# A change to a kernel

A Trainium2 kernel in Tile for eight cores. Each change is traced through the code before it is run; then its result is given, and at the end why.

## The inputs

From the reference program:

~~~python
D_MODEL = 2048
BATCH = 1
SEQ = 512
DEPTH = 1
GRID_W = 64
CTX_LEN = 256
D_MIX = D_MODEL
D_S5 = D_MIX // 2
D_CONV = D_MIX - D_S5
S5_GROUP = 16
S5_GROUPS = D_S5 // S5_GROUP
S5_STATE = 64
N_DIR = 2
CONV_WIDTH = 3
D_IN = 2 * D_S5 + 4 * D_CONV
DEEPNORM_ALPHA = (2.0 * DEPTH) ** 0.25
DEEPNORM_BETA = (8.0 * DEPTH) ** -0.25
LN_EPS = 1e-6
DT_MIN = 1e-3
DT_MAX = 1e-1
kernel_name = 'hybrid_s5_shortconv_deepnorm_dit'
_drawn_inputs = setup_float32
def setup_float32(seed: int = 0) -> dict:
    key = jax.random.key(0)
    ks = jax.random.split(key, 24)
    f32 = jnp.float32
    def nrm(k, shape, s):
        return s * jax.random.normal(k, shape, f32)
    s5_a = (DEPTH, N_DIR, S5_GROUPS, S5_STATE)
    s5_b = (DEPTH, N_DIR, S5_GROUPS, S5_STATE, S5_GROUP)
    s5_c = (DEPTH, N_DIR, S5_GROUPS, S5_GROUP, S5_STATE)
    n_idx = jnp.arange(S5_STATE, dtype=f32)
    return {
        'x': nrm(ks[0], (BATCH, SEQ, D_MODEL), 1.0),
        'c': nrm(ks[1], (BATCH, D_MODEL), 1.0),
        'ctx': nrm(ks[2], (BATCH, CTX_LEN, D_MODEL), 1.0),
        'c_ctx': nrm(ks[3], (D_MODEL,), 1.0),
        'w_ada': nrm(ks[4], (DEPTH, D_MODEL, 3 * D_MODEL), 0.5 * D_MODEL ** -0.5),
        'b_ada': nrm(ks[5], (DEPTH, 3 * D_MODEL), 0.02),
        'w_in': nrm(ks[6], (DEPTH, D_MODEL, D_IN), D_MODEL ** -0.5),
        's5_a_re': -0.5 + nrm(ks[7], s5_a, 0.01),
        's5_a_im': math.pi * n_idx + nrm(ks[8], s5_a, 0.01),
        's5_log_dt': jax.random.uniform(ks[9], (DEPTH, N_DIR, S5_GROUPS), f32,
                                        math.log(DT_MIN), math.log(DT_MAX)),
        's5_b_re': nrm(ks[10], s5_b, (2 * S5_GROUP) ** -0.5),
        's5_b_im': nrm(ks[11], s5_b, (2 * S5_GROUP) ** -0.5),
        's5_c_re': nrm(ks[12], s5_c, S5_STATE ** -0.5),
        's5_c_im': nrm(ks[13], s5_c, S5_STATE ** -0.5),
        's5_d': nrm(ks[14], (DEPTH, D_S5), 1.0),
        'w_glu': nrm(ks[15], (DEPTH, D_S5, D_S5), D_S5 ** -0.5),
        'b_glu': nrm(ks[16], (DEPTH, D_S5), 0.02),
        'conv_w': nrm(ks[17], (DEPTH, CONV_WIDTH, D_CONV), CONV_WIDTH ** -0.5),
        'conv_b': nrm(ks[18], (DEPTH, D_CONV), 0.02),
        'w_out': nrm(ks[19], (DEPTH, D_MIX, D_MODEL), DEEPNORM_BETA * D_MIX ** -0.5),
        'ln_g': 1.0 + nrm(ks[20], (DEPTH, D_MODEL), 0.02),
        'ln_b': nrm(ks[21], (DEPTH, D_MODEL), 0.02),
    }
def setup_float32(seed=0):
    import zlib
    import numpy as np
    out = dict(_drawn_inputs(seed))
    spreads = {}
    factors = {'ctx': 64.0,
     'c_ctx': 64.0,
     'b_ada': 6.986,
     's5_a_re': 64.0,
     's5_a_im': 64.0,
     's5_log_dt': 64.0,
     's5_b_re': 64.0,
     's5_b_im': 64.0,
     's5_c_re': 64.0,
     's5_c_im': 64.0,
     'w_glu': 6.407,
     'b_glu': 64.0,
     'conv_b': 32.255,
     'ln_g': 8.265,
     'ln_b': 7.949}
    for name, (base, spread) in spreads.items():
        noise = np.random.default_rng([zlib.crc32(name.encode()), seed]).standard_normal(out[name].shape)
        drawn = base * np.exp(spread * noise) if base else spread * noise
        out[name] = __import__('jax').numpy.asarray(drawn.astype(out[name].dtype))
    for name, factor in factors.items():
        out[name] = (out[name] * factor).astype(out[name].dtype)
    return out
def setup_inputs():
    return {k: jnp.asarray(v).astype(jnp.bfloat16) for k, v in setup_float32(0).items()}
~~~

## The kernel

This version passes the check below.

~~~python
import math
from concourse import mybir
import concourse.bass as bass
from concourse.masks import make_identity
from concourse.libnrt import (
    PhysicalAddress,
    get_dma_mask_from_physical,
    logical_to_physical_core_id,
)
from concourse.kernels.custom_comms.operand import DstId, remote_transfer
BF = mybir.dt.bfloat16
F32 = mybir.dt.float32
ALU = mybir.AluOpType
AF = mybir.ActivationFunctionType
AX = mybir.AxisListType
GROUPS = [list(range(8))]
ALPHA = 2.0 ** 0.25
EPS = 1e-6
MAGIC = 12582912.0
TWO_PI = 6.2831850
SH8 = ("core_a", "core_b", "hbm")
def input_shard_spec():
    return {
        "ctx": (None, SH8, None),
        "s5_a_re": (None, None, SH8, None),
        "s5_a_im": (None, None, SH8, None),
        "s5_log_dt": (None, None, SH8),
        "s5_b_re": (None, None, SH8, None, None),
        "s5_b_im": (None, None, SH8, None, None),
        "s5_c_re": (None, None, SH8, None, None),
        "s5_c_im": (None, None, SH8, None, None),
        "s5_d": (None, SH8),
        "w_glu": (None, None, SH8),
        "b_glu": (None, SH8),
        "conv_w": (None, None, SH8),
        "conv_b": (None, SH8),
        "w_out": (None, None, SH8),
        "ln_g": (None, SH8),
        "ln_b": (None, SH8),
    }
def kernel(tc, ins, outs):
    nc = tc.nc
    with (
        nc.allow_low_precision(reason="bf16 activations"),
        nc.allow_non_contiguous_dma(reason="parameter layouts"),
        tc.sbuf_pool(name="sb", bufs=1) as sb,
        tc.psum_pool(name="pm", bufs=2) as pm,
        tc.psum_pool(name="pb", bufs=1) as pb,
    ):
        _body(tc, nc, ins, outs[0], sb, pm, pb)
def _sync_dep(tc, later, earlier, why):
    tc.add_manual_dep(
        later.ins,
        earlier.ins.name,
        mybir.DependencyInfo(mybir.DependencyClass.Sync, mybir.DependencyReason.DATA),
        reason=why,
    )
def _body(tc, nc, ins, out, sb, pm, pb):
    def st(shape, dt, name, tag=None):
        return sb.tile(shape, dt, name=name, tag=tag or name)
    xg = [st([128, 8, 4, 96], BF, f"xg{i}") for i in range(4)]
    mall = st([128, 8, 4, 2], F32, "mall")
    Gall = st([128, 8, 512], BF, "Gall")
    Ocv = [st([128, 8, 256], BF, f"Ocv{i}") for i in range(2)]
    Os5 = [st([128, 8, 256], BF, f"Os5{i}") for i in range(2)]
    vall = [st([128, 8, 6], F32, f"vall{i}") for i in range(4)]
    shared = [t[:] for t in (*xg, mall, Gall, *Ocv, *Os5, *vall)]
    E = mybir.EngineType
    with (
        tc.collective(replica_groups=GROUPS, shared_outs=shared, sems=20) as cc,
        tc.manual_schedule(engines={E.PE, E.Activation, E.DVE, E.Pool, E.SP}),
    ):
        _inner(tc, nc, ins, out, sb, pm, pb, st, cc, xg, mall, Gall, Ocv, Os5, vall)
def _inner(tc, nc, ins, out, sb, pm, pb, st, cc, xg, mall, Gall, Ocv, Os5, vall):
    V, S, G, T = nc.vector, nc.scalar, nc.gpsimd, nc.tensor
    free = list(cc.sems)
    oall = [t[:].rearrange("p r k n -> p (r k n)")[:, 0:2048].rearrange("p (r c) -> p r c", r=8) for t in xg]
    HALVES = (slice(0, 8), slice(8, 16))
    NP = 9
    def bank(tag, shape, dt, name):
        return pb.tile(shape, dt, name=name, tag=tag)
    def tt(eng, out_, a, b, op):
        return eng.tensor_tensor(out_, a, b, op)
    def allgather(dst, src, pattern):
        recv = free.pop(0)
        inc = cc.remote_dma_broadcast_einops(dst, src, remote_sem=recv, repeat=pattern)
        trig = cc.triggers[-1]
        cc.wait_inc(recv, inc, acquire=[dst])
        return trig
    def send_to_first(parts):
        slots = [free.pop(0) for _ in parts]
        for arm in tc.SwitchCoreId([mybir.EngineType.Pool], n=256):
            first = arm.logical - arm.logical % 8
            def phys(r):
                return logical_to_physical_core_id(first + r, arm.node_id_4, trn_type="TRN2")
            me, rank, dst = arm.pa.phys, arm.logical % 8, phys(0)
            pa = PhysicalAddress.from_phys(dst)
            arrivals = sum(bin(get_dma_mask_from_physical(phys(r), dst)).count("1") for r in range(1, 8))
            for (n, pr), slot in zip(parts, slots):
                if rank != 0:
                    cc.remote_dma_fused([
                        remote_transfer(
                            dst_ids=[DstId(rid=pa.rid, pnc=pa.pnc)],
                            dma_engine_mask=get_dma_mask_from_physical(me, dst),
                            remote_sem=slot.sem, src=oall[n][pr, 0, :], dst=oall[n][pr, rank, :],
                        )
                    ])
                else:
                    cc.wait_inc(slot, arrivals, acquire=[oall[n][pr]])
    xs = st([96, 2048], BF, "xs")
    prow = st([22, 128], BF, "prow")
    ldt = st([8, 2], BF, "ldt")
    rows = st([32, 128], BF, "rows")
    barow = st([4, 128], BF, "barow")
    btr = st([16, 2, 64, 16], BF, "btr")
    cn = st([128, 2, 2, 64], BF, "cn")
    dcol = st([128, 1], BF, "dcol")
    wg = st([128, 8, 128], BF, "wg")
    wa = [st([128, 16, 256], BF, f"wa{s}") for s in range(2)]
    wu = st([128, 16, 128], BF, "w_u")
    wav = ins["w_ada"][0].rearrange("(k p) (s r c) -> p s k r c", p=128, s=3, r=8)
    w_in = ins["w_in"][0].rearrange("(k p) (s r c) -> p s k r c", p=128, s=6, r=8)
    bav = ins["b_ada"][0].rearrange("(s r b p) -> s r b p", s=3, r=8, b=2)
    xr = ins["x"][0].rearrange("(r t) d -> r t d", r=8)
    nc.sync.dma_start(out=xs[0:32, :], in_=ins["ctx"][0])
    nc.scalar.dma_start(out=prow[0:8, :], in_=ins["s5_a_re"][0].rearrange("d (a b) p -> (d a) (b p)", b=2))
    nc.scalar.dma_start(out=prow[8:16, :], in_=ins["s5_a_im"][0].rearrange("d (a b) p -> (d a) (b p)", b=2))
    nc.scalar.dma_start(out=rows[0:16, :], in_=ins["c"][0].rearrange("(k p) -> k p", p=128))
    nc.scalar.dma_start(out=rows[16:32, :], in_=ins["c_ctx"][:].rearrange("(k p) -> k p", p=128))
    G.dma_start(out=ldt[:], in_=ins["s5_log_dt"][0].rearrange("d (a b) -> (d a) b", b=2))
    pid = nc.sync.partition_id()
    def slab_part(t, s, ks):
        return nc.sync.dma_start(
            out=t[:, ks, :], in_=w_in[:, s, ks, bass.ds(pid, 1), :].rearrange("p k r c -> p k (r c)")
        )
    def ada_part(s, dst, ks):
        return nc.sync.dma_start(
            out=dst[:, ks, :], in_=wav[:, s, ks, bass.ds(pid, 1), :].rearrange("p k r c -> p k (r c)")
        )
    slabs = {"zs": st([128, 16, 128], BF, "w_zs")}
    QUARTERS = [slice(4 * i, 4 * i + 4) for i in range(4)]
    nc.sync.dma_start(out=xs[32:96, :], in_=xr[bass.ds(pid, 1), :, :].rearrange("r t d -> (r t) d"))
    ada_part(0, wa[0], slice(0, 16))
    for s in range(2):
        nc.sync.dma_start(out=barow[2 * s : 2 * s + 2, :], in_=bav[s, bass.ds(pid, 1)].rearrange("r b p -> (r b) p"))
    for ks in HALVES:
        ada_part(1, wa[1], ks)
    slab_part(wu, 0, QUARTERS[0])
    for ri, nm in enumerate(("s5_c_re", "s5_c_im")):
        nc.sync.dma_start(out=cn[:, :, ri, :], in_=ins[nm][0].rearrange("d g h p -> (g h) d p"))
    for ri, nm in enumerate(("s5_b_re", "s5_b_im")):
        nc.sync.dma_start(out=btr[8 * ri : 8 * ri + 8], in_=ins[nm][0].rearrange("d (a b) p h -> (d a) b p h", b=2))
    warm = st([1, 1], F32, "warm")
    ident = st([128, 128], BF, "ident")
    make_identity(nc, ident[:])
    ramp = st([128, 96], F32, "ramp")
    G.iota(ramp[:], pattern=[[1, 96]], base=0, channel_multiplier=0,
           allow_small_or_imprecise_dtypes=True)
    mhalf = st([128, 4], F32, "mhalf")
    G.memset(mhalf[:], -0.5)
    qpi = st([128, 1], F32, "qpi")
    G.memset(qpi[:], 1.5707962)
    epsc = st([128, 1], F32, "epsc")
    G.memset(epsc[:], EPS)
    S.activation(warm[:], mhalf[0:1, 0:1], AF.Exp)
    pidx = st([128, 1], mybir.dt.int32, "pidx")
    G.iota(pidx[:], pattern=[[0, 1]], base=0, channel_multiplier=1)
    G.dma_start(out=dcol[:], in_=ins["s5_d"][0].rearrange("(p o) -> p o", o=1))
    G.dma_start(out=prow[16:19, :], in_=ins["conv_w"][0])
    G.dma_start(out=prow[19:20, :], in_=ins["conv_b"][:])
    G.dma_start(out=prow[20:21, :], in_=ins["b_glu"][:])
    R = st([128, 2, 8, 16, 16], BF, "R")
    Rv = [R[:, ri].rearrange("p (i d a) m h -> p d i a (m h)", i=2, d=2) for ri in range(2)]
    for ri in range(2):
        G.memset(Rv[ri][:, 0, :, :, 128:256], 0.0)
        G.memset(Rv[ri][:, 1, :, :, 0:128], 0.0)
    def uord(ap):
        return ap.rearrange("p (d i a) -> p i d a", d=2, i=2)
    def uview(ap):
        return ap.rearrange("p (i d a) -> p i d a", d=2, i=2)
    ldx = st([8, 2, 64], BF, "ldx")
    scol = st([128, 24], F32, "scol")
    are, aim = scol[:, 0:8], scol[:, 8:16]
    dt_ = st([128, 8], F32, "dt")
    zr = st([128, 8], F32, "zr")
    tau = st([128, 8], F32, "tau")
    rnd = st([128, 8], F32, "rnd")
    tau8 = st([128, 8], F32, "tau8")
    xa = st([128, 2, 8, NP + 1], F32, "xa")
    ya = st([128, 2, 8, NP + 1], F32, "ya")
    ek = st([128, 8, NP], F32, "ek")
    th = st([128, 8], F32, "th")
    sa = st([128, 2, 8, NP + 1], F32, "sa")
    def frac(x, r):
        V.tensor_scalar(r, x, MAGIC, None, ALU.add)
        V.tensor_scalar(r, r, MAGIC, None, ALU.subtract)
        tt(V, x, x, r, ALU.subtract)
    def negfrac(y, x):
        V.tensor_scalar(y, x, MAGIC, None, ALU.add)
        V.scalar_tensor_tensor(y, y, MAGIC, x, ALU.subtract, ALU.subtract)
    perm = st([96, 96], BF, "perm")
    V.tensor_copy(perm[:, 0:32], ident[0:96, 31::-1])
    V.tensor_copy(perm[:, 32:96], ident[0:96, 95:31:-1])
    hmask = st([128, 16], F32, "hmask")
    V.tensor_reduce(hmask[:], ident[:].rearrange("p (g h) -> p h g", h=16), AX.X, ALU.add)
    V.tensor_scalar(pidx[:], pidx[:], 16, 4, ALU.bitwise_and, ALU.logical_shift_right)
    gmask = st([128, 2], F32, "gmask")
    V.tensor_copy(gmask[:, 1:2], pidx[:])
    V.tensor_scalar(gmask[:, 0:1], gmask[:, 1:2], -1.0, 1.0, ALU.mult, ALU.add)
    V.tensor_copy(ldx[:], ldt[:].unsqueeze(2).to_broadcast([8, 2, 64]))
    pps = bank("b0", [128, 24], BF, "pps")
    T.transpose(pps[:, 16:24], ldx[:].rearrange("a b p -> a (b p)"), ident[0:8, 0:8])
    T.transpose(pps[:, 0:16], prow[0:16, :], ident[0:16, 0:16])
    tps = bank("b2", [128, 32], BF, "tps")
    T.transpose(tps[:], rows[:], ident[0:32, 0:32])
    bst = st([96, 4, 6], F32, "bst")
    def row_stats(i):
        V.bn_stats(bst[:, i, :], xs[:, 512 * i : 512 * (i + 1)])
    cT = st([128, 32], F32, "cT")
    cth = st([128, 32], F32, "cth")
    sT = st([128, 16, 2], BF, "sT")
    for x in (2, 0, 1):
        V.tensor_copy(uview(scol[:, 8 * x : 8 * x + 8]), uord(pps[:, 8 * x : 8 * x + 8]))
        if x == 2:
            S.activation(dt_[:], scol[:, 16:24], AF.Exp)
    tt(V, zr[:], are, dt_[:], ALU.mult)
    tt(V, ek[:], zr[:].unsqueeze(2).to_broadcast([128, 8, NP]),
       ramp[:, 0:NP].unsqueeze(1).to_broadcast([128, 8, NP]), ALU.mult)
    S.activation(ek[:], ek[:], AF.Exp)
    S.activation(th[:], zr[:], AF.Tanh, scale=0.5)
    V.scalar_tensor_tensor(tau[:], aim, 1.0 / (2.0 * math.pi), dt_[:], ALU.mult, ALU.mult)
    row_stats(0)
    V.tensor_copy(cT[:], tps[:])
    S.activation(cth[:], cT[:], AF.Tanh, scale=0.5)
    S.activation(warm[:], mhalf[0:1, 0:1], AF.Sin)
    for q in range(1, 4):
        row_stats(q)
    mv = st([96, 2], F32, "mv")
    V.bn_aggr(mv[:], bst[:].rearrange("p a s -> p (a s)"))
    rstd = st([96, 1], F32, "rstd")
    V.tensor_scalar(rstd[:], mv[:, 1:2], EPS, None, ALU.add)
    tt(G, rstd[:], rstd[:], mhalf[0:96, 0:1], ALU.pow)
    V.scalar_tensor_tensor(cth[:], cth[:], 1.0, cT[:], ALU.add, ALU.mult)
    V.tensor_scalar(sT[:].rearrange("p k w -> p w k"), cth[:].rearrange("p (w k) -> p w k", w=2), 0.5, None, ALU.mult)
    frac(tau[:], rnd[:])
    xn = st([96, 2048], BF, "xn")
    nbias = st([96, 1], F32, "nbias")
    V.scalar_tensor_tensor(nbias[:], mv[:, 0:1], -1.0, rstd[:], ALU.mult, ALU.mult)
    V.tensor_scalar(xn[:, 0:1024], xs[:, 0:1024], mv[:, 0:1], rstd[:], ALU.subtract, ALU.mult)
    S.activation(xn[:, 1024:2048], xs[:, 1024:2048], AF.Identity, scale=rstd[:], bias=nbias[:])
    xT = st([128, 16, 96], BF, "xT")
    xtp = [bank(f"b{4 + half}", [128, 8, 96], BF, f"xtp{half}") for half in range(2)]
    bap = bank("b0", [128, 4], BF, "bap")
    mps = [bank(f"b{(3, 2)[b]}", [128, 2, 2], F32, f"mps{b}") for b in range(2)]
    T.transpose(bap[:], barow[:], ident[0:4, 0:4])
    def mods(s, ks):
        for b in range(2):
            for k in range(ks.start, ks.stop):
                T.matmul(mps[b][:, s, :], wa[s][:, k, 128 * b : 128 * b + 128], sT[:, k, :],
                         start=(k == 0), stop=(k == 15))
    mods(0, slice(0, 16))
    for k in range(16):
        T.transpose(xtp[k // 8][:, k % 8, :], xn[:, 128 * k : 128 * k + 128], ident[0:96, 0:96])
    V.tensor_scalar(tau8[:], tau[:], 8.0, None, ALU.mult)
    frac(tau8[:], rnd[:])
    V.tensor_copy(xT[:, 0:8, :], xtp[0][:])
    S.copy(xT[:, 8:16, :], xtp[1][:])
    def share_tokens(i):
        return allgather(xg[i][:].rearrange("p r k n -> p r (k n)"),
                         xT[:, 4 * i : 4 * i + 4, :].rearrange("p k n -> p (k n)"), "R p c -> S p R c")
    trig = [share_tokens(0)]
    xr2 = st([128, 8, 96], F32, "xr2")
    yr = st([128, 8, 96], F32, "yr")
    tt(G, xr2[:], tau8[:].unsqueeze(2).to_broadcast([128, 8, 96]),
       ramp[:].unsqueeze(1).to_broadcast([128, 8, 96]), ALU.mult)
    G.tensor_scalar(yr[:], xr2[:], MAGIC, None, ALU.add)
    tt(V, xa[:, 0, :, 0:NP], tau[:].unsqueeze(2).to_broadcast([128, 8, NP]),
       ramp[:, 0:NP].unsqueeze(1).to_broadcast([128, 8, NP]), ALU.mult)
    V.tensor_scalar(xa[:, 0, :, NP], tau[:], 0.5, None, ALU.mult)
    V.tensor_scalar(xa[:, 1], xa[:, 0], 0.25, None, ALU.add)
    negfrac(ya[:], xa[:])
    S.activation(sa[:], ya[:], AF.Sin, scale=-TWO_PI)
    for ks in HALVES:
        mods(1, ks)
    bacol = st([128, 4], F32, "bacol")
    V.tensor_copy(bacol[:], bap[:])
    V.tensor_scalar(bacol[:, 2:4], bacol[:, 2:4], 1.0, None, ALU.add)
    cz = st([128, 2, 2, 128], BF, "cz")
    cps = bank("b0", [128, 2, 2, 128], BF, "cps")
    cpad = st([128, 2, 2, 4, 2, 16], BF, "cpad")
    cpf = cpad[:].rearrange("p d r a b h -> p d r (a b h)")
    rot = st([128, 2, 8, 96], BF, "rot")
    dec = st([128, 8, 96], F32, "dec")
    mloc = st([128, 4, 2], F32, "mloc")
    for b in range(2):
        mods_done = tt(V, mloc[:].rearrange("p (s b) w -> p b s w", b=2)[:, b], mps[b][:],
                       bacol[:].rearrange("p (s b) -> p b s", b=2)[:, b].unsqueeze(2).to_broadcast([128, 2, 2]), ALU.add)
    allgather(mall[:], mloc[:], "R p b w -> S p R b w")
    trig.append(share_tokens(1))
    for q in (1, 2):
        _sync_dep(tc, slab_part(wu, 0, QUARTERS[q]), mods_done, "leave room for the exchanges")
    P = st([128, 2, 8, NP], F32, "P")
    tt(V, P[:, 0], ek[:], sa[:, 1, :, 0:NP], ALU.mult)
    tt(V, P[:, 1], ek[:], sa[:, 0, :, 0:NP], ALU.mult)
    PW = st([128, 2, 2, 8, 8], BF, "PW")
    Pv = P[:].rearrange("p r (i d a) k -> p d (r i) a k", i=2, d=2)
    PX = [st([128, 16, 8, 16], BF, f"PX{i}") for i in range(2)]
    def order_powers(wv, lo, hi):
        o = PW[:, wv].rearrange("p r (i d a) k -> p d (r i) a k", i=2, d=2)
        V.tensor_copy(o[:, 0], Pv[:, 0, :, :, lo])
        V.tensor_copy(o[:, 1], Pv[:, 1, :, :, hi])
    def widen_powers(wv):
        G.tensor_copy(PX[wv][:].rearrange("p u k h -> p (u k) h"),
                      PW[:, wv].rearrange("p r u k -> p (r u k)").unsqueeze(2).to_broadcast([128, 128, 16]))
    V.tensor_scalar(hmask[:], hmask[:], dcol[:], None, ALU.mult)
    order_powers(0, slice(7, None, -1), slice(0, 8))
    order_powers(1, slice(1, 9), slice(8, 0, -1))
    s2 = sa[:, 0, :, NP]
    x1 = st([128, 8], F32, "x1")
    x2 = st([128, 8], F32, "x2")
    x3 = st([128, 8], F32, "x3")
    xr_ = st([128, 8], F32, "xr_")
    xi_ = P[:, 1, :, 1]
    den = st([128, 8], F32, "den")
    F = st([128, 2, 8], F32, "F")
    chain = [
        lambda: V.scalar_tensor_tensor(x1[:], s2, 2.0, s2, ALU.mult, ALU.mult),
        lambda: V.scalar_tensor_tensor(x2[:], ek[:, :, 1], 1.0, th[:], ALU.add, ALU.mult),
        lambda: V.tensor_scalar(x3[:], x1[:], -1.0, 1.0, ALU.mult, ALU.add),
        lambda: tt(V, x3[:], x3[:], x2[:], ALU.mult),
        lambda: tt(V, xr_[:], x3[:], x1[:], ALU.subtract),
        lambda: tt(V, den[:], are, are, ALU.mult),
        lambda: tt(V, x1[:], aim, aim, ALU.mult),
        lambda: tt(V, den[:], den[:], x1[:], ALU.add),
        lambda: V.reciprocal(den[:], den[:]),
        lambda: tt(V, x1[:], xr_[:], are, ALU.mult),
        lambda: tt(V, x2[:], xi_, aim, ALU.mult),
        lambda: tt(V, x1[:], x1[:], x2[:], ALU.add),
        lambda: tt(V, F[:, 0], x1[:], den[:], ALU.mult),
        lambda: tt(V, x1[:], xi_, are, ALU.mult),
        lambda: tt(V, x2[:], xr_[:], aim, ALU.mult),
        lambda: tt(V, x1[:], x1[:], x2[:], ALU.subtract),
        lambda: tt(V, F[:, 1], x1[:], den[:], ALU.mult),
    ]
    c3 = st([128, 3, 8, 16], BF, "c3")
    c3v = c3[:].rearrange("p r (i d a) h -> p r d i a h", i=2, d=2)
    cpv = cpad[:].rearrange("p d r (i a) b h -> p d r i a b h", i=2)
    def modulate(i):
        for k in range(4 * i, 4 * i + 4):
            r_, kk = k // 2, k % 2
            lat, cxt = xg[i][:, :, k % 4, 32:96], xg[i][:, :, k % 4, 0:32]
            (sc, sh), (scc, shc) = [(mall[:, r_, 2 + kk, w : w + 1], mall[:, r_, kk, w : w + 1]) for w in range(2)]
            if k % 4 < 3:
                done = V.tensor_scalar(lat, lat, sc, sh, ALU.mult, ALU.add)
            else:
                S.activation(lat, lat, AF.Identity, scale=sc, bias=sh)
            if k % 4 == 0:
                S.activation(cxt, cxt, AF.Identity, scale=scc, bias=shc)
            else:
                G.tensor_scalar(cxt, cxt, scc, shc, ALU.mult, ALU.add)
        return done
    ups = [bank(f"b{4 + i}", [128, 4, 12, 8], F32, f"ups{i}") for i in range(2)]
    def u_proj(i):
        for k in range(4 * i, 4 * i + 4):
            for q in range(2):
                T.matmul(ups[q][:].rearrange("p r j t -> p r (j t)"), wu[:, k, :],
                         xg[i][:, 4 * q : 4 * q + 4, k % 4, :], start=(k == 0), stop=(k == 15))
    for b in range(2):
        S.activation(cz[:, :, :, 64 * b : 64 * b + 64], cn[:], AF.Copy, scale=gmask[:, b : b + 1])
    for d in range(2):
        for ri in range(2):
            T.transpose(cps[:, d, ri, :], cz[:, d, ri, :], ident[:])
    btp = bank("b1", [128, 16, 16], BF, "btp")
    btf = btr[:].rearrange("r b p h -> r (b p) h")
    for h in range(16):
        T.transpose(btp[:, h, :], btf[:, :, h], ident[0:16, 0:16])
    S.copy(cpf[:, :, 0, :], cps[:, :, 0, :])
    S.activation(cpf[:, :, 1, :], cps[:, :, 1, :], AF.Copy, scale=-1.0)
    bt = st([128, 2, 8, 16], F32, "bt")
    bto = bt[:].rearrange("p r (i d a) h -> p r d i a h", i=2, d=2)
    bti = btp[:].rearrange("p h (r d i a) -> p r d i a h", r=2, d=2, i=2)
    for ri in range(2):
        for d in range(2):
            S.copy(bto[:, ri, d], bti[:, ri, d])
    done = modulate(0)
    trig.append(share_tokens(2))
    _sync_dep(tc, slab_part(wu, 0, QUARTERS[3]), done, "leave room for the exchanges")
    widen_powers(0)
    for step in chain:
        step()
    u_proj(0)
    modulate(1)
    widen_powers(1)
    trig.append(share_tokens(3))
    for j in range(3):
        for d in range(2):
            tt(G, c3v[:, j, d], cpv[:, d, j % 2, :, :, 0], cpv[:, d, j % 2, :, :, 1], ALU.add)
    u_proj(1)
    V.scalar_tensor_tensor(yr[:], yr[:], MAGIC, xr2[:], ALU.subtract, ALU.subtract)
    pp3 = bank("b0", [128, 22], BF, "pp3")
    T.transpose(pp3[:], prow[:], ident[0:22, 0:22])
    pcol = st([128, 5], F32, "pcol")
    V.tensor_copy(pcol[:], pp3[:, 16:21])
    hbglu = st([128, 1], F32, "hbglu")
    V.tensor_scalar(hbglu[:], pcol[:, 4:5], 0.5, None, ALU.mult)
    Bb = st([128, 3, 8, 16], BF, "Bb")
    t1 = st([128, 2, 8, 16], F32, "t1", "pc")
    t2 = st([128, 2, 8, 16], F32, "t2", "ps")
    tt(V, t1[:], F[:].unsqueeze(3).to_broadcast([128, 2, 8, 16]), bt[:], ALU.mult)
    tt(V, t2[:, 0], F[:, 0].unsqueeze(2).to_broadcast([128, 8, 16]), bt[:, 1], ALU.mult)
    tt(V, t2[:, 1], F[:, 1].unsqueeze(2).to_broadcast([128, 8, 16]), bt[:, 0], ALU.mult)
    tt(V, Bb[:, 0], t1[:, 0], t1[:, 1], ALU.subtract)
    tt(V, Bb[:, 1], t2[:, 0], t2[:, 1], ALU.add)
    V.tensor_copy(Bb[:, 2], Bb[:, 0])
    inflight = [trig[-1]] * 3
    def paced(d):
        _sync_dep(tc, d, inflight[-3], "leave room for the exchanges")
        inflight.append(d)
    def load_slab(nm, s):
        slabs[nm] = st([128, 16, 128], BF, "w_" + nm, {"bg": "xn", "zc": "xs"}.get(nm))
        for ks in HALVES:
            paced(slab_part(slabs[nm], s, ks))
    for ks in (QUARTERS[0], slice(4, 16)):
        paced(slab_part(slabs["zs"], 1, ks))
    load_slab("v", 2)
    load_slab("cg", 4)
    load_slab("zc", 5)
    load_slab("bg", 3)
    paced(nc.sync.dma_start(out=wg[:], in_=ins["w_glu"][0].rearrange("(k p) n -> p k n", p=128)))
    wgate = st([128, 16, 256], BF, "wgate", "wa0")
    bgate = st([128, 2], BF, "bgate")
    wov = ins["w_out"][0].rearrange("(k p) n -> p k n", p=128)
    xres = st([128, 4, 256], BF, "xres")
    paced(nc.sync.dma_start(
        out=xres[:],
        in_=ins["x"][0].rearrange("(n p) (r c) -> p n r c", p=128, r=8)[:, :, bass.ds(pid, 1), :].rearrange("p n r c -> p n (r c)"),
    ))
    for ks in HALVES:
        paced(ada_part(2, wgate, ks))
    paced(nc.sync.dma_start(out=bgate[:], in_=bav[2, bass.ds(pid, 1)].rearrange("r b p -> p (r b)")))
    lng = st([128, 256], BF, "lng")
    lnb = st([128, 256], BF, "lnb")
    wo = st([128, 16, 256], BF, "wo", "R")
    S.activation(rot[:, 0], yr[:], AF.Sin, scale=-TWO_PI)
    S.activation(xr2[:], yr[:], AF.Abs)
    S.activation(rot[:, 1], xr2[:], AF.Sin, scale=-TWO_PI, bias=qpi[:])
    S.activation(warm[:], mhalf[0:1, 0:1], AF.Gelu_apprx_tanh)
    S.copy(dec[:], ek[:, :, 8:9].to_broadcast([128, 8, 96]))
    def widen(t3, j):
        return t3[:, j : j + 2].rearrange("p r u h -> p (r u) h").unsqueeze(2).to_broadcast([128, 16, 8, 16])
    w1 = st([128, 2, 8, 128], BF, "w1")
    w2 = st([128, 2, 8, 128], BF, "w2")
    def w4(t):
        return t[:].rearrange("p r u (k h) -> p (r u) k h", h=16)
    v1 = st([128, 2, 8, 128], BF, "v1")
    def v_half(j):
        tt(G, v1[:, j].rearrange("p u (k h) -> p u k h", h=16), PX[1][:, 8 * j : 8 * j + 8],
           c3[:, j].unsqueeze(2).to_broadcast([128, 8, 8, 16]), ALU.mult)
    modulate(2)
    v_half(0)
    tt(V, w4(w1), PX[0][:], widen(Bb, 0), ALU.mult)
    tt(V, w4(w2), PX[0][:], widen(Bb, 1), ALU.mult)
    for ri, (w_, op) in enumerate(((w1, ALU.subtract), (w2, ALU.add))):
        wv = [w_[:, j].rearrange("p (i d a) n -> p d i a n", i=2, d=2) for j in range(2)]
        tt(V, Rv[ri][:, 0, :, :, 0:128], wv[0][:, 0], wv[1][:, 0], op)
        tt(V, Rv[ri][:, 1, :, :, 128:256], wv[0][:, 1], wv[1][:, 1], op)
        if ri == 0:
            modulate(3)
    WT = st([128, 2, 8, 128], BF, "WT")
    K4 = bank("b0", [128, 240], F32, "K4")
    kb = st([128, 15, 16], BF, "kb")
    VP = st([128, 2, 8, 128], BF, "VP", "PX0")
    v2 = st([128, 2, 8, 128], BF, "v2")
    v_half(1)
    tt(G, VP[:, 0], v1[:, 0], v1[:, 1], ALU.add)
    tt(G, w4(v2), PX[1][:], widen(c3, 1), ALU.mult)
    tt(G, VP[:, 1], v2[:, 0], v2[:, 1], ALU.subtract)
    def w_tables():
        for ri in range(2):
            wtp = bank(f"b{2 + ri}", [128, 8, 128], BF, f"wtp{ri}")
            for u in range(8):
                base = 8 * ((u // 2) % 2)
                T.transpose(wtp[:, u, :], R[:, ri, u, base : base + 8, :].rearrange("p m h -> p (m h)"), ident[:])
            (V.tensor_copy if ri == 0 else S.copy)(WT[:, ri], wtp[:])
    M = st([128, 8, 8, 16], BF, "M")
    def m_kernels():
        for gp in range(4):
            first = True
            for d in range(2):
                u = (gp // 2) * 4 + d * 2 + gp % 2
                for ri in range(2):
                    T.matmul(
                        K4[32 * gp : 32 * gp + 32, :],
                        cpad[:, d, ri, gp].rearrange("p b h -> p (b h)"),
                        R[:, ri, u].rearrange("p m h -> p (m h)")[:, 16 * d : 16 * d + 240],
                        start=first, stop=(d == 1 and ri == 1),
                        tile_position=(0, 32 * gp),
                    )
                    first = False
        S.copy(kb[:].rearrange("p m h -> p (m h)"), K4[:])
        tt(V, kb[:, 7, :], K4[:, 112:128], hmask[:], ALU.add)
    mtp = bank("b1", [128, 8, 128], BF, "mtp")
    def m_transposes():
        for t_ in range(8):
            T.transpose(mtp[:, t_, :], kb[:, 7 - t_ : 15 - t_, :].rearrange("p m h -> p (m h)"), ident[:])
    def m_tables():
        S.copy(M[:].rearrange("p g t h -> p t g h"), mtp[:].rearrange("p t (g h) -> p t g h", h=16))
    class Projection:
        def __init__(self, name):
            self.w, self.k = slabs[name], 0
            self.ps = pm.tile([128, 512], F32, name=name + "ps", tag="mm")
        def run(self, n):
            for k in range(self.k, self.k + n):
                T.matmul(self.ps[:].rearrange("p (r n) -> p r n", r=8), self.w[:, k, :],
                         xg[k // 4][:, :, k % 4, 32:96], start=(k == 0), stop=(k == 15))
            self.k += n
            return self.ps
    def gate_parts(ps, name):
        t_ = st([128, 512], BF, name + "_t")
        S.activation(t_[:], ps[:], AF.Tanh, scale=0.5)
        z_ = st([128, 512], BF, name + "_z", "gate_z")
        S.copy(z_[:], ps[:])
        return t_, z_
    def gate_join(t_, z_, name):
        V.scalar_tensor_tensor(t_[:], t_[:], 1.0, z_[:], ALU.add, ALU.mult)
        return t_
    zsp = Projection("zs")
    u_proj(2)
    u_proj(3)
    ut = st([128, 96, 8], BF, "ut")
    for q in range(2):
        eng = V.tensor_copy if q == 0 else S.copy
        eng(ut[:, 32 + 32 * q : 64 + 32 * q, :].rearrange("p (r j) t -> p r j t", r=4), ups[q][:, :, 4:12, :])
        eng(ut[:, 16 * q : 16 * q + 16, :].rearrange("p (r j) t -> p r j t", r=4), ups[q][:, :, 0:4, :])
    V.memset(dec[:, :, 0:1], 0.0)
    w_tables()
    us = st([96, 8, 8, 16], BF, "us")
    usp = [bank(f"b{4 + q}", [96, 4, 128], BF, f"usp{q}") for q in range(2)]
    for q in range(2):
        for t_ in range(4):
            T.transpose(usp[q][:, t_, :], ut[:, :, 4 * q + t_], ident[:])
        eng = V.tensor_copy if q == 0 else S.copy
        eng(us[:, :, 4 * q : 4 * q + 4, :].rearrange("j g t h -> j t g h"),
            usp[q][:].rearrange("j t (g h) -> j t g h", h=16))
    zsp.run(6)
    uc = st([128, 2, 2, 4, 96], BF, "uc")
    for i in range(2):
        for d in range(2):
            utp = bank(f"b{2 + 2 * i + d}", [128, 4, 96], BF, f"utp{i}{d}")
            for g in range(4):
                T.transpose(utp[:, g, :], us[:, 4 * i + g].rearrange("j t h -> j (t h)"),
                            ident[0:96, 0:96] if d == 0 else perm[:])
            (V.tensor_copy if d == 0 else S.copy)(uc[:, i, d], utp[:])
    Gy = st([64, 2, 8, 4, 16], BF, "Gy")
    Gc = st([128, 64, 8], BF, "Gc")
    Gcf = Gc[:].rearrange("p j t -> p (j t)")
    wins, full = slice(31, 95), slice(0, 96)
    wsb = [st([128, 2, 2, 2, 96], BF, f"wsb{i}") for i in range(2)]
    hs = [st([128, 2, 4, 64], BF, f"hs{i}") for i in range(2)]
    def chunk_inputs(i):
        for d in range(2):
            wps = bank(f"b{((0, 2), (3, 4))[i][d]}", [128, 2, 2, 96], F32, f"wps{i}{d}")
            for ri in range(2):
                for a in range(2):
                    for b in range(2):
                        T.matmul(
                            wps[64 * b : 64 * b + 64, ri, a, :],
                            WT[:, ri, 4 * i + 2 * d + a, 64 * b : 64 * b + 64],
                            uc[:, i, d, 2 * a + b, :],
                            start=True, stop=True,
                        )
            (V.tensor_copy if (i, d) == (0, 0) else S.copy)(wsb[i][:, :, d], wps[:])
    def states(i):
        us_ = slice(4 * i, 4 * i + 4)
        wf = wsb[i][:].rearrange("p r d a j -> p r (d a) j")
        def rb(ri, w):
            return rot[:, ri, us_, w].unsqueeze(1).to_broadcast([128, 2, 4, w.stop - w.start])
        qc = st([128, 2, 4, 96], BF, f"qc{i}", "qc")
        qs = st([128, 2, 4, 96], BF, f"qs{i}", "qs")
        tt(V, qc[:], wf, rb(1, full), ALU.mult)
        tt(V, qs[:], wf, rb(0, full), ALU.mult)
        gi = st([128, 2, 4, 96], BF, f"gi{i}", "gi")
        tt(V, gi[:, 0], qc[:, 0], qs[:, 1], ALU.add)
        tt(V, gi[:, 1], qc[:, 1], qs[:, 0], ALU.subtract)
        go = st([128, 2, 4, 96], BF, f"go{i}")
        for ri in range(2):
            V.tensor_tensor_scan(
                go[:, ri].rearrange("p a j -> p (a j)"),
                dec[:, us_].rearrange("p a j -> p (a j)"),
                gi[:, ri].rearrange("p a j -> p (a j)"),
                0.0, ALU.mult, ALU.add,
            )
        pc = st([128, 2, 4, 64], BF, f"pc{i}", "pc")
        ps_ = st([128, 2, 4, 64], BF, f"ps{i}", "ps")
        tt(V, pc[:], go[:, :, :, wins], rb(1, wins), ALU.mult)
        tt(V, ps_[:], go[:, :, :, wins], rb(0, wins), ALU.mult)
        for d in range(2):
            u2 = slice(2 * d, 2 * d + 2)
            jj = slice(None) if d == 0 else slice(None, None, -1)
            tt(V, hs[i][:, 0, u2, jj], pc[:, 0, u2], ps_[:, 1, u2], ALU.subtract)
            tt(V, hs[i][:, 1, u2, jj], ps_[:, 0, u2], pc[:, 1, u2], ALU.add)
    def outputs(i):
        yps = [bank(f"b{4 + b}", [64, 2, 128], F32, f"yps{i}{b}") for b in range(2)]
        for a in range(2):
            for b in range(2):
                g = 2 * a + b
                T.matmul(yps[b][:, a, :], uc[:, i, 0, g, 32:96], M[:, 4 * i + g].rearrange("p t h -> p (t h)"),
                         start=(a == 0), stop=False, skip_group_check=True)
        for a in range(2):
            for d in range(2):
                for ri in range(2):
                    for b in range(2):
                        pb_ = slice(64 * b, 64 * b + 64)
                        T.matmul(yps[b][:, a, :], hs[i][pb_, ri, 2 * d + a, :], VP[pb_, ri, 4 * i + 2 * d + a, :],
                                 start=False, stop=(d == 1 and ri == 1), skip_group_check=True)
        for b in range(2):
            S.activation(
                Gy[:, i].rearrange("j t (a b) h -> j b a t h", b=2)[:, b],
                yps[b][:].rearrange("j a (t h) -> j a t h", h=16),
                AF.Gelu_apprx_tanh,
            )
    def gather_g(i):
        gtp = bank("b0", [128, 8, 64], BF, f"gtp{i}")
        pr = slice(64 * i, 64 * i + 64)
        for t_ in range(8):
            T.transpose(gtp[pr, t_, :], Gy[:, i, t_].rearrange("j g h -> j (g h)"), ident[0:64, 0:64])
        S.copy(Gc[pr].rearrange("p j t -> p t j"), gtp[pr])
        allgather(Gall[pr], Gcf[pr], "R p n -> S p R n")
    m_kernels()
    chunk_inputs(0)
    m_transposes()
    chunk_inputs(1)
    zsp.run(10)
    m_tables()
    states(0)
    zs_t, zs_z = gate_parts(zsp.ps, "zs")
    vpj = Projection("v")
    vpj.run(16)
    vsb = st([128, 512], F32, "vsb", "btr")
    S.copy(vsb[:], vpj.ps[:])
    cgp = Projection("cg")
    cgp.run(4)
    outputs(0)
    cgp.run(6)
    gather_g(0)
    inflight += [cc.triggers[-1]] * 3
    for ks in HALVES:
        paced(nc.sync.dma_start(out=wo[:, ks], in_=wov[:, ks]))
    cgp.run(2)
    states(1)
    zs2 = gate_join(zs_t, zs_z, "zs")
    outputs(1)
    cgp.run(4)
    sv = st([128, 512], F32, "sv")
    tt(V, sv[:], cgp.ps[:], vsb[:], ALU.mult)
    gps = bank("b1", [128, 2], F32, "gps")
    gsum = st([128, 2], F32, "gsum")
    gcol = st([128, 2], BF, "gcol")
    gtps = bank("b4", [128, 2, 128], F32, "gtps")
    gbc = st([128, 256], BF, "gbc")
    wog = st([128, 16, 256], BF, "wog", "wa1")
    def gate_columns():
        for b in range(2):
            for k in range(16):
                T.matmul(gps[:, b : b + 1], wgate[:, k, 128 * b : 128 * b + 128], sT[:, k, 0:1],
                         start=(k == 0), stop=(k == 15))
        tt(V, gsum[:], gps[:], bgate[:], ALU.add)
        V.tensor_scalar(gcol[:], gsum[:], 1.0 / ALPHA, None, ALU.mult)
    def gate_rows():
        for b in range(2):
            T.matmul(gtps[:, b, :], gcol[:, b : b + 1].to_broadcast([128, 128]), ident[:], start=True, stop=True)
        S.copy(gbc[:], gtps[:].rearrange("p b n -> p (b n)"))
    def fold_gate(ks):
        tt(V, wog[:, ks], wo[:, ks], gbc[:].unsqueeze(1).to_broadcast([128, 8, 256]), ALU.mult)
    gate_columns()
    gather_g(1)
    inflight += [cc.triggers[-1]] * 3
    paced(nc.sync.dma_start(out=lng[:], in_=ins["ln_g"][0].partition_broadcast(128)))
    paced(nc.sync.dma_start(out=lnb[:], in_=ins["ln_b"][0].partition_broadcast(128)))
    cvt = st([128, 512], F32, "cvt", "xT")
    V.tensor_scalar(cvt[:], sv[:], pcol[:, 1:2], pcol[:, 3:4], ALU.mult, ALU.add)
    s3 = sv[:].rearrange("p (r c) -> p r c", c=64)
    cv3 = cvt[:].rearrange("p (r c) -> p r c", c=64)
    V.scalar_tensor_tensor(cv3[:, :, 1:64], s3[:, :, 0:63], pcol[:, 0:1], cv3[:, :, 1:64], ALU.mult, ALU.add)
    V.scalar_tensor_tensor(cv3[:, :, 0:63], s3[:, :, 1:64], pcol[:, 2:3], cv3[:, :, 0:63], ALU.mult, ALU.add)
    zpj = Projection("zc")
    zpj.run(2)
    gate_rows()
    zpj.run(14)
    gz = st([128, 512], BF, "gz")
    V.scalar_tensor_tensor(gz[:], zs2[:], 0.25, Gcf, ALU.mult, ALU.mult)
    fold_gate(HALVES[0])
    zc2 = gate_join(*gate_parts(zpj.ps, "zc"), "zc")
    cb = st([128, 512], F32, "cb", "btr")
    V.scalar_tensor_tensor(cb[:], cvt[:], 0.5, zc2[:], ALU.mult, ALU.mult)
    sg = st([128, 512], BF, "sg")
    os5 = st([128, 512], BF, "os5")
    ocv = st([128, 512], BF, "ocv")
    def conv_gate(hf):
        ts = slice(256 * hf, 256 * hf + 256)
        ps = pm.tile([128, 256], F32, name=f"bgps{hf}", tag="mm")
        for k in range(16):
            T.matmul(ps[:].rearrange("p (r n) -> p r n", r=4), slabs["bg"][:, k, :],
                     xg[k // 4][:, 4 * hf : 4 * hf + 4, k % 4, 32:96], start=(k == 0), stop=(k == 15))
        tt(V, ocv[:, ts], ps[:], cb[:, ts], ALU.mult)
        allgather(Ocv[hf][:], ocv[:, ts], "R p n -> S p R n")
    def glu(hf):
        ts = slice(256 * hf, 256 * hf + 256)
        glp = bank(f"b{2 + hf}", [128, 256], F32, f"glp{hf}")
        for r in range(8):
            T.matmul(glp[:], wg[:, r, :], Gall[:, r, ts], start=(r == 0), stop=(r == 7))
        S.activation(sg[:, ts], glp[:], AF.Tanh, scale=0.5, bias=hbglu[:])
        V.scalar_tensor_tensor(os5[:, ts], sg[:, ts], 1.0, gz[:, ts], ALU.add, ALU.mult)
        allgather(Os5[hf][:], os5[:, ts], "R p n -> S p R n")
    conv_gate(0)
    glu(0)
    fold_gate(HALVES[1])
    glu(1)
    S.activation(warm[:], epsc[0:1, :], AF.Sqrt)
    lnga = st([128, 256], F32, "lnga")
    S.mul(lnga[:], lng[:], ALPHA)
    conv_gate(1)
    ops = [bank(f"b{i}", [128, 256], F32, f"ops{i}") for i in (1, 5, 2, 3)]
    vst = st([128, 4, 6], F32, "vst")
    def project_out(n, src, k0, last):
        for r in range(8):
            T.matmul(ops[n][:], src[n // 2][:, r, 128 * (n % 2) : 128 * (n % 2) + 128],
                     wog[:, k0 + r, :], start=False, stop=last and r == 7)
    for n in range(4):
        T.matmul(ops[n][:], ident[:], xres[:, n], start=True, stop=False)
    for n in range(4):
        project_out(n, Os5, 0, False)
        project_out(n, Ocv, 8, True)
    mv2 = st([128, 4, 2], F32, "mv2")
    rs2 = st([128, 4], F32, "rs2")
    vv = st([128, 4, 256], F32, "vv", "w1")
    def stats(n):
        V.bn_stats(vst[:, n, :], ops[n][:])
        allgather(vall[n][:], vst[:, n, :], "R p s -> S p R s")
    def scale_of(n):
        V.bn_aggr(mv2[:, n, :], vall[n][:].rearrange("p r s -> p (r s)"))
        S.activation(rs2[:, n : n + 1], mv2[:, n, 1:2], AF.Sqrt, scale=ALPHA * ALPHA, bias=epsc[:])
    def center(n):
        V.scalar_tensor_tensor(vv[:, n], ops[n][:], mv2[:, n, 0:1], lnga[:], ALU.subtract, ALU.mult)
    def finish(n):
        V.reciprocal(rs2[:, n : n + 1], rs2[:, n : n + 1])
        V.scalar_tensor_tensor(oall[n][:, 0, :], vv[:, n], rs2[:, n : n + 1], lnb[:], ALU.mult, ALU.add)
    whole = slice(0, 128)
    parts = [[(0, whole)], [(1, whole)], [(2, whole)], [(3, slice(0, 64)), (3, slice(64, 128))]]
    stats(0)
    for n in range(4):
        scale_of(n)
        if n == 2:
            stats(3)
        center(n)
        if n < 2:
            stats(n + 1)
        finish(n)
        send_to_first(parts[n])
    with tc.If(pid == 0):
        for n, pr in sum(parts, []):
            nc.sync.dma_start(
                out=out[0, 128 * n + pr.start : 128 * n + pr.stop, :].rearrange("t (r c) -> t r c", r=8),
                in_=oall[n][pr],
            )
~~~

## The check

Each version is built for the chip and then run in the instruction-level simulator with its race detector on. The run must end, and the outputs must be finite and agree with the reference within bounds. A version can fail by a data race, a semaphore race, a deadlock, NaN or inf, wrong values, a read of memory that it has not written, or a refusal by the build. The simulator fills memory that was never written with NaN and refuses most reads of bytes that still belong to an earlier tile. Tile gives a tile its slot at its first write; tiles of one tag take their slots in the order in which the code first writes them, while other ready work may be reordered; a deadlock over slots is found when the kernel is built. The race detector takes semaphore waits and drains, with what follows from them, as order. Queue order serves between TensorE's matmuls and transposes, except in the row-tile case below; on another engine it does not order a compute instruction's write after an earlier compute instruction's read, whatever the distance. It also counts as data races, when nothing orders them, two engines on one PSUM bank and 32-partition quadrant, reads included; two matmuls from different row tiles of one tiling mode into one bank and quadrant; and two Pool instructions in which different Q7 cores both read or both write the same 16 partitions, the cores being counted from each operand's start partition. A wait on an engine's compute instruction covers its earlier compute instructions. Most reads of SBUF or PSUM bytes last written under another tensor's name are refused, padding included.

## Change 1, to the kernel above

~~~diff
--- before.py
+++ after.py
@@ -316,48 +316,41 @@
     order_powers(0, slice(7, None, -1), slice(0, 8))
     order_powers(1, slice(1, 9), slice(8, 0, -1))
     s2 = sa[:, 0, :, NP]
-    x1 = st([128, 8], F32, "x1")
-    x2 = st([128, 8], F32, "x2")
-    x3 = st([128, 8], F32, "x3")
-    xr_ = st([128, 8], F32, "xr_")
     xi_ = P[:, 1, :, 1]
-    den = st([128, 8], F32, "den")
+    x1, x2, x3, xr_, q1, q2, q3, q4, y1, y2, den = (st([128, 8], F32, f"fx{i}")[:] for i in range(11))
     F = st([128, 2, 8], F32, "F")
     chain = [
-        lambda: V.scalar_tensor_tensor(x1[:], s2, 2.0, s2, ALU.mult, ALU.mult),
-        lambda: V.scalar_tensor_tensor(x2[:], ek[:, :, 1], 1.0, th[:], ALU.add, ALU.mult),
-        lambda: V.tensor_scalar(x3[:], x1[:], -1.0, 1.0, ALU.mult, ALU.add),
-        lambda: tt(V, x3[:], x3[:], x2[:], ALU.mult),
-        lambda: tt(V, xr_[:], x3[:], x1[:], ALU.subtract),
-        lambda: tt(V, den[:], are, are, ALU.mult),
-        lambda: tt(V, x1[:], aim, aim, ALU.mult),
-        lambda: tt(V, den[:], den[:], x1[:], ALU.add),
-        lambda: V.reciprocal(den[:], den[:]),
-        lambda: tt(V, x1[:], xr_[:], are, ALU.mult),
-        lambda: tt(V, x2[:], xi_, aim, ALU.mult),
-        lambda: tt(V, x1[:], x1[:], x2[:], ALU.add),
-        lambda: tt(V, F[:, 0], x1[:], den[:], ALU.mult),
-        lambda: tt(V, x1[:], xi_, are, ALU.mult),
-        lambda: tt(V, x2[:], xr_[:], aim, ALU.mult),
-        lambda: tt(V, x1[:], x1[:], x2[:], ALU.subtract),
-        lambda: tt(V, F[:, 1], x1[:], den[:], ALU.mult),
+        lambda: V.scalar_tensor_tensor(x1, s2, 2.0, s2, ALU.mult, ALU.mult),
+        lambda: V.scalar_tensor_tensor(x2, ek[:, :, 1], 1.0, th[:], ALU.add, ALU.mult),
+        lambda: tt(V, y1, are, are, ALU.mult),
+        lambda: tt(V, y2, aim, aim, ALU.mult),
+        lambda: V.tensor_scalar(x3, x1, -1.0, 1.0, ALU.mult, ALU.add),
+        lambda: tt(V, q2, xi_, aim, ALU.mult),
+        lambda: tt(V, y1, y1, y2, ALU.add),
+        lambda: tt(V, x3, x3, x2, ALU.mult),
+        lambda: tt(V, q4, xi_, are, ALU.mult),
+        lambda: V.reciprocal(den, y1),
+        lambda: tt(V, xr_, x3, x1, ALU.subtract),
+        lambda: tt(V, q1, xr_, are, ALU.mult),
+        lambda: tt(V, q3, xr_, aim, ALU.mult),
+        lambda: tt(V, q1, q1, q2, ALU.add),
+        lambda: tt(V, q3, q4, q3, ALU.subtract),
+        lambda: tt(V, F[:, 0], q1, den, ALU.mult),
+        lambda: tt(V, F[:, 1], q3, den, ALU.mult),
     ]
     c3 = st([128, 3, 8, 16], BF, "c3")
     c3v = c3[:].rearrange("p r (i d a) h -> p r d i a h", i=2, d=2)
     cpv = cpad[:].rearrange("p d r (i a) b h -> p d r i a b h", i=2)
+    SPLIT = [("VVVS", "SGSV")] * 3 + [("VVVV", "SGSG")]
     def modulate(i):
         for k in range(4 * i, 4 * i + 4):
-            r_, kk = k // 2, k % 2
-            lat, cxt = xg[i][:, :, k % 4, 32:96], xg[i][:, :, k % 4, 0:32]
-            (sc, sh), (scc, shc) = [(mall[:, r_, 2 + kk, w : w + 1], mall[:, r_, kk, w : w + 1]) for w in range(2)]
-            if k % 4 < 3:
-                done = V.tensor_scalar(lat, lat, sc, sh, ALU.mult, ALU.add)
-            else:
-                S.activation(lat, lat, AF.Identity, scale=sc, bias=sh)
-            if k % 4 == 0:
-                S.activation(cxt, cxt, AF.Identity, scale=scc, bias=shc)
-            else:
-                G.tensor_scalar(cxt, cxt, scc, shc, ALU.mult, ALU.add)
+            r_, kk, m = k // 2, k % 2, k % 4
+            for w, (ts, eng) in enumerate(((slice(32, 96), SPLIT[i][0][m]), (slice(0, 32), SPLIT[i][1][m]))):
+                ap, sc, sh = xg[i][:, :, m, ts], mall[:, r_, 2 + kk, w : w + 1], mall[:, r_, kk, w : w + 1]
+                if eng == "S":
+                    S.activation(ap, ap, AF.Identity, scale=sc, bias=sh)
+                else:
+                    done = (V if eng == "V" else G).tensor_scalar(ap, ap, sc, sh, ALU.mult, ALU.add)
         return done
     ups = [bank(f"b{4 + i}", [128, 4, 12, 8], F32, f"ups{i}") for i in range(2)]
     def u_proj(i):
@@ -365,28 +358,30 @@
             for q in range(2):
                 T.matmul(ups[q][:].rearrange("p r j t -> p r (j t)"), wu[:, k, :],
                          xg[i][:, 4 * q : 4 * q + 4, k % 4, :], start=(k == 0), stop=(k == 15))
-    for b in range(2):
-        S.activation(cz[:, :, :, 64 * b : 64 * b + 64], cn[:], AF.Copy, scale=gmask[:, b : b + 1])
-    for d in range(2):
-        for ri in range(2):
-            T.transpose(cps[:, d, ri, :], cz[:, d, ri, :], ident[:])
     btp = bank("b1", [128, 16, 16], BF, "btp")
     btf = btr[:].rearrange("r b p h -> r (b p) h")
     for h in range(16):
         T.transpose(btp[:, h, :], btf[:, :, h], ident[0:16, 0:16])
     S.copy(cpf[:, :, 0, :], cps[:, :, 0, :])
     S.activation(cpf[:, :, 1, :], cps[:, :, 1, :], AF.Copy, scale=-1.0)
+    for b in range(2):
+        S.activation(cz[:, :, :, 64 * b : 64 * b + 64], cn[:], AF.Copy, scale=gmask[:, b : b + 1])
+    for d in range(2):
+        for ri in range(2):
+            T.transpose(cps[:, d, ri, :], cz[:, d, ri, :], ident[:])
+    for step in chain[:7]:
+        step()
+    done = modulate(0)
+    trig.append(share_tokens(2))
+    _sync_dep(tc, slab_part(wu, 0, QUARTERS[3]), done, "leave room for the exchanges")
+    widen_powers(0)
     bt = st([128, 2, 8, 16], F32, "bt")
     bto = bt[:].rearrange("p r (i d a) h -> p r d i a h", i=2, d=2)
     bti = btp[:].rearrange("p h (r d i a) -> p r d i a h", r=2, d=2, i=2)
     for ri in range(2):
         for d in range(2):
             S.copy(bto[:, ri, d], bti[:, ri, d])
-    done = modulate(0)
-    trig.append(share_tokens(2))
-    _sync_dep(tc, slab_part(wu, 0, QUARTERS[3]), done, "leave room for the exchanges")
-    widen_powers(0)
-    for step in chain:
+    for step in chain[7:]:
         step()
     u_proj(0)
     modulate(1)
@@ -397,22 +392,13 @@
             tt(G, c3v[:, j, d], cpv[:, d, j % 2, :, :, 0], cpv[:, d, j % 2, :, :, 1], ALU.add)
     u_proj(1)
     V.scalar_tensor_tensor(yr[:], yr[:], MAGIC, xr2[:], ALU.subtract, ALU.subtract)
-    pp3 = bank("b0", [128, 22], BF, "pp3")
-    T.transpose(pp3[:], prow[:], ident[0:22, 0:22])
-    pcol = st([128, 5], F32, "pcol")
-    V.tensor_copy(pcol[:], pp3[:, 16:21])
-    hbglu = st([128, 1], F32, "hbglu")
-    V.tensor_scalar(hbglu[:], pcol[:, 4:5], 0.5, None, ALU.mult)
     Bb = st([128, 3, 8, 16], BF, "Bb")
     t1 = st([128, 2, 8, 16], F32, "t1", "pc")
     t2 = st([128, 2, 8, 16], F32, "t2", "ps")
     tt(V, t1[:], F[:].unsqueeze(3).to_broadcast([128, 2, 8, 16]), bt[:], ALU.mult)
     tt(V, t2[:, 0], F[:, 0].unsqueeze(2).to_broadcast([128, 8, 16]), bt[:, 1], ALU.mult)
     tt(V, t2[:, 1], F[:, 1].unsqueeze(2).to_broadcast([128, 8, 16]), bt[:, 0], ALU.mult)
-    tt(V, Bb[:, 0], t1[:, 0], t1[:, 1], ALU.subtract)
-    tt(V, Bb[:, 1], t2[:, 0], t2[:, 1], ALU.add)
-    V.tensor_copy(Bb[:, 2], Bb[:, 0])
-    inflight = [trig[-1]] * 3
+    inflight = [trig[-2]] * 3
     def paced(d):
         _sync_dep(tc, d, inflight[-3], "leave room for the exchanges")
         inflight.append(d)
@@ -442,6 +428,7 @@
     lnb = st([128, 256], BF, "lnb")
     wo = st([128, 16, 256], BF, "wo", "R")
     S.activation(rot[:, 0], yr[:], AF.Sin, scale=-TWO_PI)
+    modulate(2)
     S.activation(xr2[:], yr[:], AF.Abs)
     S.activation(rot[:, 1], xr2[:], AF.Sin, scale=-TWO_PI, bias=qpi[:])
     S.activation(warm[:], mhalf[0:1, 0:1], AF.Gelu_apprx_tanh)
@@ -456,16 +443,17 @@
     def v_half(j):
         tt(G, v1[:, j].rearrange("p u (k h) -> p u k h", h=16), PX[1][:, 8 * j : 8 * j + 8],
            c3[:, j].unsqueeze(2).to_broadcast([128, 8, 8, 16]), ALU.mult)
-    modulate(2)
     v_half(0)
+    tt(V, Bb[:, 0], t1[:, 0], t1[:, 1], ALU.subtract)
+    tt(V, Bb[:, 1], t2[:, 0], t2[:, 1], ALU.add)
+    V.tensor_copy(Bb[:, 2], Bb[:, 0])
     tt(V, w4(w1), PX[0][:], widen(Bb, 0), ALU.mult)
+    modulate(3)
     tt(V, w4(w2), PX[0][:], widen(Bb, 1), ALU.mult)
     for ri, (w_, op) in enumerate(((w1, ALU.subtract), (w2, ALU.add))):
         wv = [w_[:, j].rearrange("p (i d a) n -> p d i a n", i=2, d=2) for j in range(2)]
         tt(V, Rv[ri][:, 0, :, :, 0:128], wv[0][:, 0], wv[1][:, 0], op)
         tt(V, Rv[ri][:, 1, :, :, 128:256], wv[0][:, 1], wv[1][:, 1], op)
-        if ri == 0:
-            modulate(3)
     WT = st([128, 2, 8, 128], BF, "WT")
     K4 = bank("b0", [128, 240], F32, "K4")
     kb = st([128, 15, 16], BF, "kb")
@@ -526,6 +514,12 @@
         return t_
     zsp = Projection("zs")
     u_proj(2)
+    pp3 = bank("b0", [128, 22], BF, "pp3")
+    T.transpose(pp3[:], prow[:], ident[0:22, 0:22])
+    pcol = st([128, 5], F32, "pcol")
+    V.tensor_copy(pcol[:], pp3[:, 16:21])
+    hbglu = st([128, 1], F32, "hbglu")
+    V.tensor_scalar(hbglu[:], pcol[:, 4:5], 0.5, None, ALU.mult)
     u_proj(3)
     ut = st([128, 96, 8], BF, "ut")
     for q in range(2):
~~~

### Trace

1. The diff, hunk by hunk, without judgement.
   - Hunk 1a: the names `x1`, `x2`, `x3`, `xr_`, `den` become eleven [128, 8] F32 tiles `fx0`..`fx10`, and the 17 lambdas are reordered.
   - Hunk 1b: `SPLIT` picks the engine for each `modulate` step over `xg` and `mall`.
   - Hunk 2: the `cz` activations and the `cps` transposes (tag b0) move below the `cpf` copies; `chain[:7]`, `modulate(0)`, `share_tokens(2)`, a `wu` load and `widen_powers(0)` move ahead of the `bt` copies.
   - Hunk 3: the `pp3`/`pcol`/`hbglu` block and the three `Bb` lines leave; `inflight` starts from `trig[-2]`.
   - Hunks 4 and 5: `modulate(2)`, the `Bb` lines and `modulate(3)` get new places.
   - Hunk 6: the `pp3` block (tag b0) lands between `u_proj(2)` and `u_proj(3)`.

2. Chain arithmetic. Is a value read before it is made, or a term altered?
   - The first seven steps are `x1`, `x2`, `y1`=are², `y2`=aim², `x3`=1−x1, `q2`=xi·aim, `y1`+=`y2`. They need `s2`, `ek`, `th`, `P`, `are` and `aim`, all written earlier.
   - The next ten are `x3`·=`x2`, `q4`=xi·are, `den`=1/`y1`, `xr_`=x3−x1, `q1`=xr·are, `q3`=xr·aim, `q1`+=`q2`, `q3`=`q4`−`q3`, then F0=`q1`·den and F1=`q3`·den.
   - The old chain gave (xr·are+xi·aim)·den and (xi·are−xr·aim)·den, which are the same formulas. Eleven names unpack from `range(11)`. The growth is six tiles of 32 data bytes per partition, which is small.

3. `modulate`. Do the scale and shift columns still match?
   - For w=0 the slice is 32:96 with `mall[..., 0:1]`, and for w=1 it is 0:32 with `mall[..., 1:2]`. The old `lat` and `cxt` used the same pairs.
   - Trip k=0, i=0: m=0, latent "V", context "S". Trip k=3: latent "S", context "V". Trip k=15, i=3: m=3, latent "V", context "G".
   - `done` is always bound; for i=0 its last value is the DVE context step at m=3, which serves `_sync_dep` as an instruction. Pool touches only `xg` and `mall`, both SBUF, so its lack of PSUM access does not matter here.

4. Hunk 2, the `cps` block. The writer and the reader, in the new order:
   - `S.copy(cpf[:, :, 0, :], cps[:, :, 0, :])`
   - `S.activation(cpf[:, :, 1, :], cps[:, :, 1, :], AF.Copy, scale=-1.0)`
   - then `S.activation(cz[...], cn[:], AF.Copy, scale=gmask[...])` for b=0 and 1
   - then `T.transpose(cps[:, d, ri, :], cz[:, d, ri, :], ident[:])` for (d, ri) = (0,0), (0,1), (1,0), (1,1).

   Does anything else write `cps` before the first copy? The name appears at `cps = bank("b0", [128, 2, 2, 128], BF, "cps")`, which is only a `tile()` call, then in these two reads and in the transposes. No printed line fills it earlier.

5. Could the scheduler repair this by running the transposes first? The copies come earlier in code order, so the later transposes form a write after a read: they wait for the copies, not the reverse. The Activation queue also holds both copies ahead of the `cz` activations, and the transposes need `cz`. Raising the transposes above the copies would therefore contradict the traced order. The read comes first on every schedule.

6. What bytes does the copy meet? `cps` covers 2·2·128·2 = 1024 bytes per partition of tag b0, which has one slot.
   - Earlier users of b0 are `pps` (24 BF, 48 bytes) and `bap` (4 BF, 8 bytes).
   - The copy with ri=0 reads, per d, 128 elements: bytes 0–255 and 512–767. Bytes 0–47 at most were written, under other tensors' names; the rest of those spans has no writer on that tag.
   - Tile gives `cps` its slot at its first write, which comes after this read. Whether the builder objects to a slotless tile or the simulator refuses the access, the fault is a read of memory that `cps` has not written.

7. Consequence, were it to run on: `cpf` views `cpad`, which feeds `c3v` through the Pool adds and `m_kernels` as the stationary operand. The later transposes fill `cps` with right data that no line copies out again. Wrong or NaN data would follow, but after the refused read.

8. Could a deadlock come sooner? The transposes wait for the copies, the copies wait for no later instruction, and `bap` is released after `bacol` reads it, earlier on DVE. No cycle appears in these lines.

9. `bt` and `Bb`. `btp` (b1) is still written by its 16 transposes before the `bt` copies, and `bt` is read by `t1` later. `Bb` now follows `v_half(0)`; its reader `tt(V, w4(w1), PX[0][:], widen(Bb, 0), ALU.mult)` comes after all three writes. `t1` and `t2` hold tags pc and ps until then, and the next users `pc0` and `ps0` come in `states(0)`.

10. `pp3` and pacing. First writes on b0 now run `cps`, `pp3`, `K4`; `K4`'s first write is in `m_kernels()`, after `V.tensor_copy(pcol[:], pp3[:, 16:21])`. Outside this block, `pcol` and `hbglu` are first read much later. `trig[-2]` is the trigger of `share_tokens(2)`, an earlier instruction, so the paced loads may start sooner but their slot waits remain Tile's.

11. `modulate(2)` and `modulate(3)`. Each writes `xg[i]` after the acquire of its own allgather, and `u_proj(2)` and `u_proj(3)` still follow both.

12. Weighing. The `cpf` copies read `cps` before its only writer on every schedule; nothing else found competes. A builder check might name it first, yet its substance is an unwritten read. The forecast is a failure as a read of memory never written or still holding another tile's data.

Verdict before the run: it reads memory that it has not written, or goes out of bounds (chance of passing: 2 in 100).

### Result

The version failed with a data race.

~~~text
concourse.bass_interp.WorkerRaceCondition: Worker process crashed during simulation: 1 (exit code 1), 2 (exit code 1), 3 (exit code 1), 4 (exit code 1), 5 (exit code 1), 6 (exit code 1), 7 (exit code 1), 8 (exit code 1)
Worker 1 raised bass_rust.PsumBankConflict: PSUM bank conflict (core 0): Activation READ(cps_351) and the earlier DVE READ(bap_245) both use PSUM bank 2, partitions 0-31, and nothing orders them: the earlier instruction is DVE instruction #38 and engine Activation is only synchronized with DVE instructions through #37. Two engines may not access one 2048-byte PSUM bank within the same 32-partition quadrant at the same time, reads included and whether or not their bytes overlap (here partitions 0-127 on DVE and 0-127 on Activation): the bank is one single-ported RAM per partition and the hardwa [cut]
Prior Instruction I-348 : DVE TensorCopy out=[dt.float32@bacol_347_set:[[4, 128], [1, 4]]] in=[dt.bfloat16@bap_245_set:[[4, 128], [1, 4]]]  update:S[DVE_88]++1 layer=timed_kernel
Current Instruction I-407 : ACT TensorCopy out=[dt.bfloat16@cpad_352_set:[[512, 128], [256, 2], [1, 128]]] in=[dt.bfloat16@cps_351_set:[[512, 128], [256, 2], [1, 128]]]  update:S[Activation_88]++1 layer=timed_kernel
Prior Instruction Traceback:
File "kernel.py", line 50, in kernel
_body(tc, nc, ins, outs[0], sb, pm, pb)
File "kernel.py", line 73, in _body
_inner(tc, nc, ins, out, sb, pm, pb, st, cc, xg, mall, Gall, Ocv, Os5, vall)
File "kernel.py", line 286, in _inner
V.tensor_copy(bacol[:], bap
~~~

## Trying a fix

Step 4 found it: Activation I-407, `cpad_352` from `cps_351`, precedes every `cps` write. Without that first write it takes no ordering against tag b0's `bap_245`, read by DVE I-348 (#38; waits reach #37). The copies must follow the four transposes, which also keeps the `btp` work first.

~~~diff
--- before.py
+++ after.py
@@ -363,6 +363,4 @@
     for h in range(16):
         T.transpose(btp[:, h, :], btf[:, :, h], ident[0:16, 0:16])
-    S.copy(cpf[:, :, 0, :], cps[:, :, 0, :])
-    S.activation(cpf[:, :, 1, :], cps[:, :, 1, :], AF.Copy, scale=-1.0)
     for b in range(2):
         S.activation(cz[:, :, :, 64 * b : 64 * b + 64], cn[:], AF.Copy, scale=gmask[:, b : b + 1])
@@ -370,4 +368,6 @@
         for ri in range(2):
             T.transpose(cps[:, d, ri, :], cz[:, d, ri, :], ident[:])
+    S.copy(cpf[:, :, 0, :], cps[:, :, 0, :])
+    S.activation(cpf[:, :, 1, :], cps[:, :, 1, :], AF.Copy, scale=-1.0)
     for step in chain[:7]:
         step()
~~~

The first transpose now claims b0 after `bap` is released, and both copies wait for the transposes, so the bank access is ordered and `cpad` receives defined data. No tile or byte is added. Activation holds `cz` before the copies and TensorE needs nothing later, so no cycle forms. The remaining risk is a hidden fault in the moved `pp3` block, the new engine split or the earlier paced loads; their printed dependencies look sound. Chance of passing: 91 in 100.

The patched version passed the check.

The run confirms that, with both `cpf` copies below the four transposes, the change passes this check; the patched version was not run on a chip. The patch cures the fault, since `cps` is filled before it is read. It gives up only the placing of the copies ahead of the `cz` activations. Moving the `cz` activations and transposes back above the `btp` block is another place to mend. The other hunks passed together, and none was tested alone.

## Why change 1 failed

The deciding rule stands in the check's text and in the message: two engines on one PSUM bank and quadrant need an order, reads included. Before the change, the first transpose into `cps` waited for `bap`'s last reader, and the `cpf` copies waited for the transposes.

A chip would be harmed too: the right transposes are never copied out. Besides, the Trainium skill (PSUM page) says that colliding reads mostly return wrong data.

The trace in hindsight. Steps 4 to 6 found the misplaced lines but took the failure to be the unwritten read. Step 6 says the fault "is a read of memory that `cps` has not written", assuming that this check would speak first. It lists `pps` and `bap` as the earlier users of b0, but it does not ask which engine read `bap` last or whether Activation waits for that read.

Step 8 came closest: "`bap` is released after `bacol` reads it, earlier on DVE." Being earlier in the code on DVE orders nothing for Activation. Listing Activation's waits before the first `cpf` copy would have shown it: the Sin on `sa` needs `ya`, `bacol` comes later on DVE, and nothing up to the copy needs the `bacol` copy.

Step 7's "after the refused read" falls with step 6; the run stopped at the conflict, and no run shows the values further on. Step 6's byte counts are right. Step 12's "nothing else found competes" overlooks the unordered pair of reads on b0, which was reported first, and the verdict's kind of failure falls with it. The trace named no separate second fault, and the patched version showed none.

To carry over. When a move puts a read of a PSUM tile before the tile's first write, also look for the last access by another engine to the earlier tile of that tag: the write carried the wait for it, and the bank conflict may be reported before the unwritten read.
